# A change to a kernel

A Trainium2 kernel in Tile. Each change is traced through the code before it is run; then its result is given, and at the end why.

## The inputs

From the reference program:

~~~python
D_MODEL = 1024
BATCH = 1
SEQ = 512
DEPTH = 1
GLA_HEADS = 4
GLA_DK = 128
GLA_DV = 128
GLA_RANK = 16
GLA_TAU = 16.0
GLA_CHUNK = 64
CONV_CH = D_MODEL // 2
CONV_K = 3
SWA_Q_HEADS = 8
SWA_KV_HEADS = 2
SWA_HEAD_DIM = 64
SWA_WINDOW = 128
D_FF = 2816
FFN_CONV_K = 3
N_BRANCH = 3
EPS = 1e-6
MIX_SIZES = (
    GLA_HEADS * GLA_DK,
    GLA_HEADS * GLA_DK,
    GLA_HEADS * GLA_DV,
    GLA_HEADS * GLA_DV,
    GLA_RANK,
    CONV_CH,
    CONV_CH,
    CONV_CH,
    SWA_Q_HEADS * SWA_HEAD_DIM,
    SWA_KV_HEADS * SWA_HEAD_DIM,
    SWA_KV_HEADS * SWA_HEAD_DIM,
    N_BRANCH * D_MODEL,
)
D_IN_TOTAL = sum(MIX_SIZES)
DEPTH_2 = 2
ATTN_HEADS = 8
ATTN_HEAD_DIM = 64
ATTN_WIDTH = ATTN_HEADS * ATTN_HEAD_DIM
IDX_HEADS = 4
IDX_HEAD_DIM = 64
MAX_TOPK = 256
Q_BLOCK = 128
HGRN_HEADS = 4
HGRN_KEY_DIM = 128
HGRN_VAL_DIM = 128
HGRN_F_WIDTH = HGRN_HEADS * HGRN_KEY_DIM
HGRN_WIDTH = HGRN_HEADS * HGRN_VAL_DIM
HGRN_CHUNK = 64
D_FF_2 = -(-8 * D_MODEL // (3 * 256)) * 256
def setup_inputs(seed=0):
    out = dict(first_inputs(seed))
    for name, value in second_inputs(seed + 1).items():
        if name != "x":
            out[name + "_2"] = value
    return out
def setup_inputs(seed=0):
    import zlib
    import numpy as np
    out = dict(_drawn_inputs(seed))
    spreads = {}
    factors = {'gla_b_alpha': 8.0,
     'gla_norm_g': 7.172,
     'swa_sinks': 8.0,
     'g_ffn': 3.686,
     'norm_mix_2': 5.458,
     'norm_ffn_2': 4.767,
     'q_norm_2': 8.0,
     'k_norm_2': 8.0,
     'hgrn_norm_2': 8.0,
     'hgrn_lower_bound_2': 6.152}
    for name, (base, spread) in spreads.items():
        noise = np.random.default_rng([zlib.crc32(name.encode()), seed]).standard_normal(out[name].shape)
        drawn = base * np.exp(spread * noise) if base else spread * noise
        out[name] = __import__('jax').numpy.asarray(drawn.astype(out[name].dtype))
    for name, factor in factors.items():
        out[name] = (out[name] * factor).astype(out[name].dtype)
    return out
~~~

## The kernel

This version passes the check below. Parts that the changes do not touch are left out, as marked.

~~~python
import math
from contextlib import ExitStack
import numpy as np
import concourse.bass as bass
import concourse.tile as tile
from concourse import mybir
from concourse._compat import with_exitstack
F32 = mybir.dt.float32
F32R = mybir.dt.float32r
I32 = mybir.dt.int32
U8 = mybir.dt.uint8
AF = mybir.ActivationFunctionType
OP = mybir.AluOpType
AX = mybir.AxisListType
P = 128
T = 512
NT = 4
KD = 8
KF = 22
EPS = 1e-6
NEG = -1e30
UNSEEN = -2e38
TAKEN = -3e38
VEC = {}
# ... lines 25 to 30 left out
NVEC = _n
CST = {}
# ... lines 33 to 36 left out
NCST = _n
LEVELS = (32, 16, 8, 4, 2, 1)
def constants():
    c = np.zeros((P, NCST), np.float32)
    def put(name, a):
        c[:, CST[name][0]:CST[name][1]] = a
    i = np.arange(P)[:, None]
    j = np.arange(P)[None, :]
    put("ident", i == j)
    put("inv", np.float32(10000.0) ** (-np.arange(0, 64, 2, dtype=np.float32) / np.float32(64)))
    k = np.arange(2 * P)[None, :]
    dist = P + i - k
# ... lines 49 to 52 left out
    for h in LEVELS:
        n = np.repeat(np.arange(64 // h), h)[None, :]
        m.append((i // (2 * h) == n) & (i % (2 * h) < h))
    return c, np.concatenate(m, axis=1).astype(np.float32)
class Builder:
    def __init__(self, ctx, tc, A):
        self.tc = tc
        self.nc = tc.nc
        self.A = A
        pool = lambda name, **kw: ctx.enter_context(tc.tile_pool(name=name, **kw))
        self.cp = pool("consts", bufs=1)
        self.hp = pool("resid", bufs=1)
        self.wp = pool("weights", bufs=3)
        self.xp = pool("acts", bufs=1)
        self.bp = pool("work", bufs=1)
        self.sp = pool("small", bufs=1)
        self.pp = pool("psum", bufs=4, space=bass.MemoryType.PSUM)
        self.count = 0
        self.mixing()
        self.dbg = {}
    def t(self, name, dtype=F32, shape=None):
        return self.bp.tile(shape or [P, T], dtype, name=name, tag="t", bufs=self.NB)
    NB = 45
    NU = 8
    def mixing(self):
        self.lows = [self.nc.gpsimd, self.nc.gpsimd, self.nc.vector]
    def feeding(self):
        self.lows = [self.nc.vector]
    def u(self, name, dtype=F32, shape=None):
        return self.bp.tile(shape or [P, T], dtype, name=name, tag="u", bufs=self.NU)
    def small(self, name, n, bufs=3, dtype=F32):
        return self.sp.tile([P, n], dtype, name=name, tag=f"s{n}_{name}", bufs=bufs)
    def mm(self, shape=None):
        return self.pp.tile(shape or [P, T], F32, name="mm", tag="mm", bufs=3)
    def at(self, shape=None):
        return self.pp.tile(shape or [P, T], F32, name="at", tag="at", bufs=5)
    def vec(self, name, i=0):
        a = VEC[name][0] + i
        return self.vecs[:, a:a + 1]
    def cst(self, name):
        a, b = CST[name]
        return self.csts[:, a:b]
    def mul(self, out, a, b, pool=False):
        (self.nc.gpsimd if pool else self.nc.vector).tensor_tensor(out, a, b, op=OP.mult)
    def weights(self, src, n):
        nc = self.nc
        with self.tc.high_priority():
            raw = self.wp.tile([P, n, P], F32, name="wraw", tag="wraw", bufs=3)
            nc.sync.dma_start(raw, src)
            wh = self.wp.tile([P, n, P], F32R, name="whi", tag="whi", bufs=3)
            wl = self.wp.tile([P, n, P], F32R, name="wlo", tag="wlo", bufs=3)
            nc.scalar.copy(wh, raw)
            eng = self.lows[self.count % len(self.lows)]
            self.count += 1
            eng.tensor_tensor(wl, raw, wh.bitcast(F32), op=OP.subtract)
        return wh, wl
    def accumulate(self, ps, w, xs, first=True, last=True):
        wh, wl = w
        n = len(xs)
        for i, (xh, xl) in enumerate(xs):
            self.nc.tensor.matmul(ps, wl[:, i, :], xh, start=first and i == 0, stop=False)
            self.nc.tensor.matmul(ps, wh[:, i, :], xl, start=False, stop=False)
            self.nc.tensor.matmul(ps, wh[:, i, :], xh, start=False, stop=last and i == n - 1)
    def project(self, src, X):
        w = self.first if self.first is not None else self.weights(src, len(X))
        self.first = None
        ps = self.mm()
        self.accumulate(ps, w, X)
        return ps
    def evict(self, out, ps, other=None, scale=None):
        with self.tc.high_priority():
            other = self.rstd if other is None else other
            if scale is None:
                self.nc.vector.tensor_tensor(out, ps, other, op=OP.mult)
            else:
                self.nc.vector.scalar_tensor_tensor(out, ps, scale, other, op0=OP.mult, op1=OP.mult)
        return out
    def project_long(self, src, X):
        ps = self.mm()
        n = len(X)
        for k in range(0, n, 8):
            e = min(k + 8, n)
            self.accumulate(ps, self.weights(src[:, k:e, :], e - k), X[k:e], first=k == 0, last=e == n)
        return ps
    def split(self, x, name, pool=False):
        hi = self.t(name + "h", F32R)
        lo = self.t(name + "l", F32R)
        self.nc.scalar.copy(hi, x)
        (self.nc.gpsimd if pool else self.nc.vector).tensor_sub(lo, x, hi.bitcast(F32))
        return hi, lo
    def scaled(self, ps, name, pool=None):
        o = self.t(name)
        self.evict(o, ps)
        return o
    def rsqrt(self, v, n):
        nc = self.nc
        y = self.small("rsq_y", n)
        w = self.small("rsq_w", n)
        nc.vector.tensor_scalar(y.bitcast(I32), v.bitcast(I32), -0.5, 1597463007.0, op0=OP.mult, op1=OP.add)
        for _ in range(3):
            nc.vector.tensor_tensor(w, v, y, op=OP.mult)
            nc.vector.scalar_tensor_tensor(w, w, -0.5, y, op0=OP.mult, op1=OP.mult)
            nc.vector.scalar_tensor_tensor(y, w, 1.5, y, op0=OP.add, op1=OP.mult)
        return y
    def transpose4(self, src, dst, idx=None):
        ps = self.at([P, NT, P])
        for t in range(NT):
            self.nc.tensor.transpose(ps[:, t, :], src[:, t * P:(t + 1) * P], self.ident)
        if dst is not None:
            self.nc.scalar.copy(dst, ps)
        return ps
    def sum_squares(self, pieces):
        ps = self.at([P, NT, 2])
        n = len(pieces)
        for t in range(NT):
            for i, a in enumerate(pieces):
                self.nc.tensor.matmul(ps[:, t, :], a[:, t * P:(t + 1) * P], self.ones[:, 0:2],
                                      start=i == 0, stop=i == n - 1)
        return ps[:, :, 0]
    def broadcast(self, col, name):
        nc = self.nc
        dg = self.u("diag", shape=[P, NT, P])
        for t in range(NT):
            nc.vector.tensor_scalar(dg[:, t, :], self.ident, col[:, t:t + 1], None, op0=OP.mult)
        ps = self.at()
        nc.tensor.matmul(ps, self.ones, dg.rearrange("p t q -> p (t q)"), start=True, stop=True)
        o = self.u(name) if name == "rstd1" else self.xp.tile([P, T], F32, name=name, tag="rstd", bufs=1)
        nc.scalar.copy(o, ps)
        return o
    def squares(self, h, acc, d, name):
        nc = self.nc
        if d == 0:
            nc.scalar.activation(acc, h, AF.Square)
            return None
        sq = self.u("sq")
        nc.scalar.activation(sq, h, AF.Square)
        if d < KD - 1:
            nc.gpsimd.tensor_tensor(acc, acc, sq, op=OP.add)
            return None
        return sq
    def make_x(self, d, h, g):
        nc = self.nc
        hi = self.xp.tile([P, T], F32R, name="xh", tag="xh", bufs=KD)
        lo = self.xp.tile([P, T], F32R, name="xl", tag="xl", bufs=KD)
        nc.scalar.activation(hi, h, AF.Copy, scale=g)
        nc.vector.scalar_tensor_tensor(lo, h, g, hi.bitcast(F32), op0=OP.mult, op1=OP.subtract)
        return hi, lo
    def normed(self, gname, update):
        nc = self.nc
        acc = self.u("acc")
        X = []
# ... lines 204 to 212 left out
    def normed_twice(self, g1, g2, update):
        nc = self.nc
        acc = self.u("acc")
        acc2 = self.u("acc2")
        X = []
# ... lines 218 to 241 left out
    def setup(self):
        nc, A, cp = self.nc, self.A, self.cp
        self.vecs = cp.tile([P, NVEC], F32, name="vecs")
        self.csts = cp.tile([P, NCST], F32, name="csts")
        self.ident = self.cst("ident")
        self.ones = cp.tile([P, P], F32, name="ones")
        self.h = [self.hp.tile([P, T], F32, name=f"h{d}") for d in range(KD)]
# ... lines 249 to 256 left out
    def late_setup(self):
        nc, A, cp = self.nc, self.A, self.cp
        self.masks = cp.tile([P, NT * 640], U8, name="masks")
        for a, n in ((0, P), (P, P)) + tuple((2 * P + 64 * i, 64) for i in range(6)):
            if a in (0, 2 * P):
                m = self.u("mask")
                b, w = a, min(2 * P if a == 0 else 6 * 64, T)
                nc.sync.dma_start(m[:, 0:w], A["masks"][:, a:a + w])
            nc.vector.tensor_copy(self.masks[:, NT * a:NT * (a + n)].rearrange("p (t c) -> p t c", t=NT),
                                  m[:, None, a - b:a - b + n].to_broadcast([P, NT, n]))
        self.pos = cp.tile([P, NT], I32, name="pos")
        nc.sync.dma_start(self.pos, A["pos"])
        self.sink = cp.tile([P, 8], F32, name="sink")
        nc.sync.dma_start(self.sink, A["rows"][:, 512:520])
    def log_sigmoid(self, x, name):
        nc = self.nc
        a = self.u(name + "a")
        nc.scalar.activation(a, x, AF.Abs)
        nc.scalar.activation(a, a, AF.Sigmoid)
        nc.scalar.activation(a, a, AF.Ln)
        o = self.t(name)
        nc.vector.scalar_tensor_tensor(o, x, 0.0, a, op0=OP.min, op1=OP.add)
        return o
    def chunk(self, ap, n=NT):
        return ap.rearrange("p (n c) -> p n c", n=n)
    def level(self, B, q, k, h, escale):
# ... lines 283 to 285 left out
        D = self.u("lvd")
# ... lines 287 to 291 left out
        X = self.u("lvx")
# ... lines 293 to 298 left out
    def level64(self, B, q, k, escale, AT):
        nc = self.nc
        X = self.level(B, q, k, 64, escale)
        ps = self.at([P, NT, 64])
        for t in range(NT):
            nc.tensor.matmul(ps[0:64, t, :], X[:, t * P:t * P + 64], X[:, t * P + 64:(t + 1) * P],
                             start=True, stop=True)
        nc.vector.tensor_copy(self.chunk(AT)[0:64, :, 64:P], ps[0:64])
    def recurrence(self, B, q, k, v, AT, escale, gcols, gate, name):
        nc = self.nc
        E = self.u("rE")
# ... lines 310 to 314 left out
        D = self.u("rD")
# ... lines 316 to 325 left out
        S = self.u("rS", shape=[P, NT - 1, P])
# ... lines 327 to 338 left out
        nc.vector.reduce_sum(ss, sq, axis=AX.X)
        nc.vector.tensor_scalar(ss, ss, 1.0 / P, EPS, op0=OP.mult, op1=OP.add)
        r = self.rsqrt(ss, NT)
        on = self.u("ron", shape=[P, NT, P])
# ... lines 343 to 347 left out
    def gla_head(self, B, q, k, v, gate, name):
        nc = self.nc
        AT = self.t("AT")
        nc.gpsimd.memset(AT, 0.0)
        n = 8
        D = self.u("gD")
        nc.vector.tensor_tensor(self.chunk(D, n), self.chunk(B, n),
                                self.chunk(B, n)[:, :, 31:32].to_broadcast([P, n, 64]), op=OP.subtract)
        E = self.u("gE")
# ... lines 357 to 366 left out
    def hgrn_head(self, B, q, k, v, gate, name):
        nc = self.nc
        AT = self.t("AT")
        nc.gpsimd.memset(AT, 0.0)
        ps = self.at([P, NT, P])
        for t in range(NT):
            nc.tensor.matmul(ps[:, t, :], k[:, t * P:(t + 1) * P], q[:, t * P:(t + 1) * P], start=True, stop=True)
        nc.vector.copy_predicated(AT, self.masks[:, T:2 * T], ps.rearrange("p n c -> p (n c)"))
        self.level64(B, q, k, 1.0, AT)
        for i, h in enumerate(LEVELS):
            X = self.level(B, q, k, h, 1.0)
            ps = self.at([P, NT, 64])
            m = 64 // h
            for t in range(NT):
                rhs = X[:, t * P:(t + 1) * P].rearrange("p (n s r) -> p n s r", n=m, s=2)[:, :, 1, :]
                nc.tensor.matmul(ps[:, t, :].rearrange("p (n r) -> p n r", n=m), X[:, t * P:(t + 1) * P], rhs,
                                 start=True, stop=True)
            n = T // (2 * h)
            out = AT.rearrange("p (n s r) -> p n s r", n=n, s=2)[:, :, 1, :]
            mk = self.masks[:, 2 * T + i * 256:2 * T + (i + 1) * 256].rearrange("p (n r) -> p n r", n=n)
            nc.vector.copy_predicated(out, mk, ps.rearrange("p t (n r) -> p (t n) r", n=m))
        return self.recurrence(B, q, k, v, AT, 1.0, None, gate, name)
    def scan(self, x, name):
        o = self.t(name)
        for t in range(NT):
            c = slice(t * P, (t + 1) * P)
            self.nc.vector.tensor_tensor_scan(o[:, c], self.ones, x[:, c], 0.0, op0=OP.mult, op1=OP.add)
        return o
    def tokens(self, ps, name):
        nc = self.nc
        d = self.u(name + "d")
        self.evict(d, ps)
        o = self.t(name, shape=[P, NT, P])
        self.transpose4(d, o)
        return o
    def probs_to_out(self, heads, den, vs, name):
        nc = self.nc
    def first_mix(self, X):
        nc, A = self.nc, self.A
        W = A["w_in"]
        it = iter(range(W.shape[0]))
        proj = lambda: self.project(W[next(it)], X)
        self.late_setup()
        sq = [self.evict(self.t("sq"), proj(), scale=0.125) for _ in range(4)]
        sk = self.scaled(proj(), "sk")
        sv = self.tokens(proj(), "sv")
        bias = [self.t("alibi", shape=[P, 2, 2 * P]) for _ in range(4)]
        for m in range(4):
            for s in range(2):
                nc.gpsimd.tensor_scalar(bias[m][:, s, :], self.cst("dist"), 2.0 ** -(2 * m + s + 1), None, op0=OP.mult)
        nsink = self.cp.tile([P, 8], F32, name="nsink")
        sink = self.sink
        nc.vector.tensor_scalar(nsink, sink, -1.0, None, op0=OP.mult)
        oT = [[self.t("so") for _ in range(4)] for _ in range(1)][0]
        for n in range(NT):
            w = P if n == 0 else 2 * P
            nm = self.small("nm", 8)
            Ls = {}
            for m2 in (0, 2):
                ps = [self.at([P, 2, 2 * P]) for _ in range(2)]
                L = [self.u("sL", shape=[P, 2, 2 * P]) for _ in range(2)]
                for m in range(2):
                    for s in range(2):
                        r = slice(64 * s, 64 * s + 64)
                        nc.tensor.matmul(ps[s][:, m, 0:w], sq[m2 + m][r, n * P:(n + 1) * P],
                                         sk[r, (n + 1) * P - w:(n + 1) * P], start=True, stop=True)
                for m in range(2):
                    for s in range(2):
                        hd = m2 + m + 4 * s
                        Ls[hd] = L[s][:, m, 0:w]
                        nc.vector.tensor_tensor_reduce(Ls[hd], ps[s][:, m, 0:w], bias[hd // 2][:, hd % 2, 2 * P - w:],
                                                       -1.0, 3e38, op0=OP.add, op1=OP.min, accum_out=nm[:, hd:hd + 1])
            nc.vector.tensor_tensor(nm, nm, nsink, op=OP.min)
            den = self.small("den", 8)
            es = self.small("es", 8)
            nc.vector.tensor_tensor(es, nm, sink, op=OP.add)
            nc.scalar.activation(es, es, AF.Exp)
            o = self.at([P, 8, 64])
            for h2 in range(0, 8, 2):
                pt = self.at([P, 2, 2, P])
                for s in range(2):
                    hd = h2 + s
                    nc.scalar.activation(Ls[hd], Ls[hd], AF.Exp, scale=-1.0,
                                         bias=nm[:, hd:hd + 1], accum_out=den[:, hd:hd + 1])
                    for kb in range(w // P):
                        nc.tensor.transpose(pt[:, s, kb, :], Ls[hd][:, kb * P:(kb + 1) * P], self.ident)
                PT = self.u("sPT", shape=[P, 2, 2, P])
                nc.scalar.copy(PT[:, :, 0:w // P, :], pt[:, :, 0:w // P, :])
                for s in range(2):
                    hd = h2 + s
                    for kb in range(w // P):
                        nc.tensor.matmul(o[:, hd, :], PT[:, s, kb, :],
# ... lines 459 to 461 left out
            nc.vector.reciprocal(den, den)
            on = self.u("son", shape=[P, 8, 64])
            nc.vector.tensor_tensor(on, o, den[:, :, None].to_broadcast([P, 8, 64]), op=OP.mult)
            ps = self.transpose4(on.rearrange("p n c -> p (n c)"), None)
            for m in range(4):
                nc.scalar.copy(oT[m][:, n * P:(n + 1) * P], ps[:, m, :])
        yswa = [self.split(oT[m], "ys") for m in range(4)]
        self.dump("yswa", [a for a, b in yswa])
        walpha = self.t("walpha")[0:16, :]
        nc.sync.dma_start(walpha, A["walpha"])
        ga = self.evict(self.t("ga"), proj())
        B, ygla = [], []
        for hd in range(4):
            ps = self.at()
            nc.tensor.matmul(ps, walpha[:, hd * P:(hd + 1) * P], ga[0:16, :], start=True, stop=True)
            x = self.u("alpha")
            nc.vector.tensor_scalar(x, ps, self.vec("b_alpha", hd), None, op0=OP.add)
            B.append(self.scan(self.log_sigmoid(x, "loga"), f"B{hd}"))
        for hd in range(4):
            k = self.scaled(proj(), "gk")
            q = self.evict(self.t("gq"), proj(), scale=128 ** -0.5)
            v = self.tokens(proj(), "gv")
            g = self.scaled(proj(), "gr")
            nc.scalar.activation(g, g, AF.Silu)
            nc.gpsimd.tensor_scalar(g, g, self.vec("gla_g", hd), None, op0=OP.mult)
            ygla.append(self.gla_head(B[hd], q, k, v, g, "yg"))
        self.dump("ygla", [a for a, b in ygla])
        yconv = []
        for c in range(4):
            cx = self.u("cx")
            self.evict(cx, proj())
            cc = self.u("cc")
            self.evict(cc, proj())
            nc.gpsimd.tensor_tensor(cc, cc, cx, op=OP.mult)
            y = self.conv(cc, [self.vec("conv_w", 4 * i + c) for i in range(3)], self.u("cy"))
            cb = self.u("cb")
            self.evict(cb, proj())
            nc.gpsimd.tensor_tensor(y, y, cb, op=OP.mult)
            yconv.append(self.split(y, "yc"))
        self.dump("yconv", [a for a, b in yconv])
        M = self.merge(W, it, X, A["w_mo"], [ygla, yconv, yswa], 5)
        return M
    def conv(self, x, w, y):
        nc = self.nc
        nc.scalar.activation(y, x, AF.Copy, scale=w[2])
        nc.vector.scalar_tensor_tensor(y[:, 1:], x[:, :T - 1], w[1], y[:, 1:], op0=OP.mult, op1=OP.add)
        nc.vector.scalar_tensor_tensor(y[:, 2:], x[:, :T - 2], w[0], y[:, 2:], op0=OP.mult, op1=OP.add)
        return y
    def gates(self, W, it, X, n):
        G = []
        for i in range(n):
            g = self.evict(self.t("gate"), self.project(W[next(it)], X))
            self.nc.scalar.activation(g, g, AF.Sigmoid)
            G.append(g)
        return G
    def merge(self, W, it, X, WO, ys, ahead):
        nc = self.nc
        n = len(ys)
        G = [self.gates(W, it, X, n) for _ in range(ahead)]
        M = []
        for m in range(KD):
            if m + ahead < KD:
                G.append(self.gates(W, it, X, n))
            for i in range(n):
                self.evict(G[m][i], self.project(WO[m, i], ys[i]), G[m][i])
            for i in range(1, n):
                nc.gpsimd.tensor_tensor(G[m][0], G[m][0], G[m][i], op=OP.add)
            M.append(self.split(G[m][0], "mg"))
        return M
    def residual(self, src, X):
        def update(d):
            ps = self.project_long(src[d], X)
            with self.tc.high_priority():
                self.nc.vector.tensor_tensor(self.h[d], self.h[d], ps, op=OP.add)
        return update
    def first_ffn(self, X):
        nc, W = self.nc, self.A["w_up"]
        acts = []
        for j in range(KF):
            ab = []
            for s in range(2):
                y = self.u("up")
                self.evict(y, self.project(W[2 * j + s], X))
                ab.append(self.conv(y, [self.vec("ffn_conv", 44 * i + KF * s + j) for i in range(3)],
                                    self.u("cy") if s else self.u("cy")))
            nc.scalar.activation(ab[0], ab[0], AF.Silu)
            nc.gpsimd.tensor_tensor(ab[0], ab[0], ab[1], op=OP.mult)
            acts.append(self.split(ab[0], "act"))
        return acts
    def second_ffn(self, l, X):
        nc, W = self.nc, self.A["w_ffn_in"][l]
        acts = []
        for j in range(KF):
            g = self.u("fg")
            self.evict(g, self.project(W[2 * j], X))
            nc.scalar.activation(g, g, AF.Silu)
            nc.gpsimd.tensor_tensor(g, g, self.rstd, op=OP.mult)
            a = self.u("act")
            self.evict(a, self.project(W[2 * j + 1], X), g)
            acts.append(self.split(a, "act"))
        return acts
    def rope_tables(self):
        nc, cp = self.nc, self.cp
        posf = cp.tile([P, NT], F32, name="posf")
        nc.vector.tensor_copy(posf, self.pos)
        self.cos2 = cp.tile([P, NT, 64], F32, name="cos2")
        self.sin2 = cp.tile([P, NT, 64], F32, name="sin2")
        ang = self.u("ang")[:, 0:P]
        n = self.u("angn")[:, 0:P]
        r = self.u("angr")[:, 0:P]
        for t in range(NT):
            nc.vector.tensor_scalar(ang[:, t * 32:(t + 1) * 32], self.cst("inv"), posf[:, t:t + 1], None, op0=OP.mult)
        big = 1.5 * 2.0 ** 23
        two_pi = 2 * math.pi
        c1 = 6.28125
        c2 = float(np.round((two_pi - c1) * 2.0 ** 21) / 2.0 ** 21)
        c3 = two_pi - c1 - c2
        r3 = r.rearrange("p (t j) -> p t j", t=NT)
        for turn in (0.0, 0.25):
            nc.vector.tensor_scalar(n, ang, 1.0 / two_pi, turn, op0=OP.mult, op1=OP.add)
            nc.vector.tensor_scalar(n, n, big, None, op0=OP.add)
            nc.vector.tensor_scalar(n, n, -big, None, op0=OP.add)
            nc.vector.scalar_tensor_tensor(r, n, -c1, ang, op0=OP.mult, op1=OP.add)
            nc.vector.scalar_tensor_tensor(r, n, -c2, r, op0=OP.mult, op1=OP.add)
            nc.vector.scalar_tensor_tensor(r, n, -c3, r, op0=OP.mult, op1=OP.add)
            if turn:
                nc.vector.tensor_scalar(r, r, math.pi / 2, None, op0=OP.add)
            nc.vector.tensor_scalar(r, r, 3.1415925, -3.1415925, op0=OP.min, op1=OP.max)
            nc.scalar.activation(r, r, AF.Sin)
            if turn:
                nc.vector.tensor_copy(self.cos2[:, :, 0:32], r3)
                nc.vector.tensor_copy(self.cos2[:, :, 32:64], r3)
            else:
                nc.vector.tensor_scalar(self.sin2[:, :, 0:32], r3, -1.0, None, op0=OP.mult)
                nc.vector.tensor_copy(self.sin2[:, :, 32:64], r3)
    def bounds(self):
# ... lines 598 to 600 left out
        c = lambda name: self.cp.tile([P, 4], F32, name=name)
# ... lines 602 to 621 left out
    def rope(self, x, C, S, heads, out):
        nc = self.nc
        xv = x.rearrange("p (h d) -> p h d", d=64)
        o = self.u("rope1", shape=[P, heads, 64])
        o2 = self.u("rope2", shape=[P, heads, 64])
        b = lambda a, n: a[:, None, :].to_broadcast([P, heads, n])
        nc.gpsimd.tensor_tensor(o, xv, b(C, 64), op=OP.mult)
        nc.vector.tensor_tensor(o2[:, :, 0:32], xv[:, :, 32:64], b(S[:, 0:32], 32), op=OP.mult)
        nc.vector.tensor_tensor(o2[:, :, 32:64], xv[:, :, 0:32], b(S[:, 32:64], 32), op=OP.mult)
        nc.gpsimd.tensor_tensor(out, o, o2, op=OP.add)
    def attention_inputs(self, proj, table, name):
        nc = self.nc
        d = [self.scaled(proj(), name + "d") for _ in range(4)]
        xs = []
        ss = self.small(name + "ss", 32, bufs=2)
        for t in range(NT):
            ps = self.at()
            for m in range(4):
                nc.tensor.transpose(ps[:, m * P:(m + 1) * P], d[m][:, t * P:(t + 1) * P], self.ident)
# ... lines 641 to 643 left out
            nc.scalar.activation(sq, ps.rearrange("p (h d) -> p h d", d=64), AF.Square)
            nc.vector.reduce_sum(ss[:, t * 8:(t + 1) * 8], sq, axis=AX.X)
            xs.append(x)
        nc.vector.tensor_scalar(ss, ss, 1.0 / 64, EPS, op0=OP.mult, op1=OP.add)
        r = self.rsqrt(ss, 32)
        outs = []
        for t in range(NT):
            o = self.u("aro", shape=[P, 8, 64])
            self.rope(xs[t], table[0][:, t, :], table[1][:, t, :], 8, o)
            nc.vector.tensor_tensor(o, o, r[:, t * 8:(t + 1) * 8, None].to_broadcast([P, 8, 64]), op=OP.mult)
            ps = self.transpose4(o.rearrange("p h d -> p (h d)"), None)
            outs.append(ps)
            yield t, ps
    def second_mix(self, l, X):
        nc, A = self.nc, self.A
        W = A["w_in2"][l]
        it = iter(range(W.shape[0]))
        proj = lambda: self.project(W[next(it)], X)
        tabs = []
        rows = self.u("rows")
        nc.sync.dma_start(rows[:, 0:256], A["rows"][:, l * 256:(l + 1) * 256])
        for s, sc in ((0, 0.125), (1, 1.0)):
            base = s * 128
            C = self.sp.tile([P, NT, 64], F32, name="tabC", tag=f"tabC{s}", bufs=1)
            S = self.sp.tile([P, NT, 64], F32, name="tabS", tag=f"tabS{s}", bufs=1)
            g = rows[:, base:base + 64]
            gs = rows[:, base + 64:base + 128]
            nc.vector.scalar_tensor_tensor(C, self.cos2, sc, g[:, None, :].to_broadcast([P, NT, 64]), op0=OP.mult, op1=OP.mult)
            nc.vector.scalar_tensor_tensor(S, self.sin2, sc, gs[:, None, :].to_broadcast([P, NT, 64]), op0=OP.mult, op1=OP.mult)
            tabs.append((C, S))
        idx = [self.scaled(proj(), "idx") for _ in range(3)]
        ikT = self.t("ikT")
        iqT = [self.t("iqT", shape=[P, 2, P]) for _ in range(NT)]
        iw = self.small("iw", 16, bufs=2)
        for t in range(NT):
            ps = self.at([P, 3, P])
            for m in range(3):
                nc.tensor.transpose(ps[:, m, :], idx[m][:, t * P:(t + 1) * P], self.ident)
# ... lines 682 to 686 left out
            self.rope(xf[:, 0:320], self.cos2[:, t, :], self.sin2[:, t, :], 5, o[:, 0:5, :])
            nc.gpsimd.tensor_copy(o[:, 5, :], o[:, 4, :])
            of = o.rearrange("p h d -> p (h d)")
            ps = self.at([P, 3, P])
            for m in range(3):
                nc.tensor.transpose(ps[:, m, :], of[:, m * P:(m + 1) * P], self.ident)
# ... lines 693 to 727 left out
        av = [self.tokens(proj(), "av") for _ in range(4)]
        oT = [self.t("ao") for _ in range(4)]
        for i in range(NT):
            w = (i + 1) * P
            o = self.at([P, 8, 64])
            den = self.small("aden", 8)
            nm = self.small("anm", 8)
            for hd in range(8):
                r = slice(64 * (hd % 2), 64 * (hd % 2) + 64)
                ps = self.at()
                nc.tensor.matmul(ps[:, 0:w], qT[i][r, hd // 2, :], kT[hd // 2][r, 0:w], start=True, stop=True)
                L = self.u("aL")
                nc.vector.tensor_tensor_reduce(L[:, 0:w], ps[:, 0:w], bias[i][:, 0:w], -1.0, 3e38,
                                               op0=OP.add, op1=OP.min, accum_out=nm[:, hd:hd + 1])
                nc.scalar.activation(L[:, 0:w], L[:, 0:w], AF.Exp, scale=-1.0, bias=nm[:, hd:hd + 1],
                                     accum_out=den[:, hd:hd + 1])
                pt = self.at([P, NT, P])
                for kb in range(i + 1):
                    nc.tensor.transpose(pt[:, kb, :], L[:, kb * P:(kb + 1) * P], self.ident)
                PT = self.u("aPT", shape=[P, NT, P])
# ... lines 748 to 751 left out
            nc.vector.reciprocal(den, den)
            on = self.u("aon", shape=[P, 8, 64])
            nc.vector.tensor_tensor(on, o, den[:, :, None].to_broadcast([P, 8, 64]), op=OP.mult)
            ps = self.transpose4(on.rearrange("p n c -> p (n c)"), None)
            for m in range(4):
                nc.scalar.copy(oT[m][:, i * P:(i + 1) * P], ps[:, m, :])
        yattn = [self.split(oT[m], "ya") for m in range(4)]
        self.dump(f"yattn{l}", [a for a, b in yattn])
        yh = []
        for hd in range(4):
            x = self.evict(self.u("hf"), proj())
            k = self.t("hk")
            nc.scalar.activation(k, x, AF.Sigmoid, scale=-1.0)
            lf = self.log_sigmoid(x, "hlf")
            if l:
# ... lines 767 to 771 left out
                nc.scalar.activation(d, d, AF.Abs)
                nc.scalar.activation(d, d, AF.Sigmoid)
                nc.scalar.activation(d, d, AF.Ln)
                nc.gpsimd.tensor_tensor(lf, lf, d, op=OP.subtract)
            B = self.scan(lf, "hB")
            q = self.scaled(proj(), "hq")
            nc.scalar.activation(q, q, AF.Silu)
            v = self.tokens(proj(), "hv")
            g = self.scaled(proj(), "hg")
            nc.scalar.activation(g, g, AF.Silu)
            nc.gpsimd.tensor_scalar(g, g, self.vec("hgrn_norm", l), None, op0=OP.mult)
            yh.append(self.hgrn_head(B, q, k, v, g, "yh"))
        self.dump(f"yh{l}", [a for a, b in yh])
        return self.merge(W, it, X, A["w_po"][l], [yattn, yh], 8)
    def dump(self, name, tiles):
        if name in self.dbg:
            for i, a in enumerate(tiles):
                self.nc.sync.dma_start(self.dbg[name][i], a.bitcast(F32) if a.dtype != F32 else a)
    def build(self, out):
        nc, A = self.nc, self.A
        self.setup()
        X = self.normed("g_mix", lambda d: None)
        M = self.first_mix(X)
        X = self.normed("g_ffn", self.residual(A["w_o"], M))
# ... lines 796 to 798 left out
        self.feeding()
        acts = self.first_ffn(X)
        X = self.normed_twice("g_final", "norm_mix0", self.residual(A["w_down"], acts))
        self.dump("h2", self.h)
        for l in range(2):
            self.mixing()
            M = self.second_mix(l, X)
            X = self.normed(f"norm_ffn{l}", self.residual(A["w_out"][l], M))
            self.dump(f"h3{l}", self.h)
            self.feeding()
            acts = self.second_ffn(l, X)
            up = self.residual(A["w_ffn_out"][l], acts)
            if l == 0:
                X = self.normed("norm_mix1", up)
            else:
                for d in range(KD):
                    up(d)
                    nc.sync.dma_start(out[d], self.h[d])
@with_exitstack
def model(ctx: ExitStack, tc: tile.TileContext, A, out, dbg=None):
    b = Builder(ctx, tc, A)
    b.dbg = dbg or {}
    b.build(out)
def column_tiles(w):
    k, n = w.shape
    return np.ascontiguousarray(w.reshape(k // P, P, n // P, P).transpose(2, 1, 0, 3))
def lay_out(x, g_mix, w_in, gla_w_alpha, gla_b_alpha, gla_norm_g, conv_w, swa_sinks, w_gla_o, w_conv_o,
            w_swa_o, w_o, g_ffn, w_up, ffn_conv_w, w_down, g_final, positions_2, w_in_2, w_proj_attn_2,
            w_proj_hgrn_2, w_out_2, norm_mix_2, norm_ffn_2, q_norm_2, k_norm_2, hgrn_norm_2,
            hgrn_lower_bound_2, w_ffn_in_2, w_ffn_out_2):
    a = {}
    a["xT"] = np.ascontiguousarray(x[0].T.reshape(KD, P, T))
    w = w_in[0]
    off = np.cumsum([0, 512, 512, 512, 512, 16, 512, 512, 512, 512, 128, 128, 3072])
    gq, gk, gv, gr, ga, cx, cb, cc, sq, sk, sv, gates = [w[:, off[i]:off[i + 1]] for i in range(12)]
    pad = lambda z: np.concatenate([z, np.zeros((z.shape[0], -z.shape[1] % P), z.dtype)], axis=1)
    heads = sq.reshape(1024, 2, 4, 64).transpose(0, 2, 1, 3).reshape(1024, 512)
    part = lambda z, i: z[:, i * P:(i + 1) * P]
    cols = [heads, sk, sv, pad(ga)] + [part(z, i) for i in range(4) for z in (gk, gq, gv, gr)]
    for c in range(4):
        cols += [part(cx, c), part(cc, c), part(cb, c)]
    for m in range(KD):
        cols += [part(gates, KD * i + m) for i in range(3)]
    a["w_in"] = column_tiles(np.concatenate(cols, axis=1))
    a["w_mo"] = np.ascontiguousarray(np.stack([column_tiles(z[0]) for z in (w_gla_o, w_conv_o, w_swa_o)], axis=1))
    a["w_o"] = column_tiles(w_o[0])
    pairs = lambda z: column_tiles(z).reshape(2, KF, P, KD, P).transpose(1, 0, 2, 3, 4).reshape(2 * KF, P, KD, P)
    a["w_up"] = np.ascontiguousarray(pairs(w_up[0]))
    a["w_down"] = column_tiles(w_down[0])
    off = np.cumsum([0, 512, 512, 512, 256, 64, 4, 512, 512, 512, 512, 1024, 1024])
    ws = []
    for l in range(2):
        w = w_in_2[l]
        aq, ak, av, iq, ik, iw, hq, hf, hi, hg, ga, gb = [w[:, off[i]:off[i + 1]] for i in range(12)]
        cols = [iq, pad(np.concatenate([ik, iw], axis=1))]
        cols += [ak, aq, av] + [part(z, i) for i in range(4) for z in (hf, hq, hi, hg)]
        for m in range(KD):
            cols += [part(ga, m), part(gb, m)]
        ws.append(column_tiles(np.concatenate(cols, axis=1)))
    a["w_in2"] = np.stack(ws)
    a["w_po"] = np.stack([np.stack([column_tiles(w_proj_attn_2[l]), column_tiles(w_proj_hgrn_2[l])], axis=1)
                          for l in range(2)])
    a["w_out"] = np.stack([column_tiles(w_out_2[l]) for l in range(2)])
    a["w_ffn_in"] = np.stack([pairs(w_ffn_in_2[l]) for l in range(2)])
    a["w_ffn_out"] = np.stack([column_tiles(w_ffn_out_2[l]) for l in range(2)])
    cols = lambda z: z.reshape(-1, P).T
    a["vecs"] = np.concatenate([cols(z) for z in (
        g_mix[0], g_ffn[0], g_final, norm_mix_2[0], norm_mix_2[1], norm_ffn_2[0], norm_ffn_2[1], gla_b_alpha[0],
        gla_norm_g[0], conv_w[0], ffn_conv_w[0], hgrn_norm_2, hgrn_lower_bound_2[0], hgrn_lower_bound_2[1])], axis=1)
    rows = []
    for l in range(2):
        for z in (q_norm_2[l], k_norm_2[l]):
            rows += [z, z[32:], z[:32]]
    a["rows"] = np.repeat(np.concatenate(rows + [swa_sinks[0]])[None, :], P, axis=0)
    a["walpha"] = gla_w_alpha[0]
    a["pos"] = positions_2.reshape(NT, P).T
    a["csts"], a["masks"] = constants()
    return {k: np.ascontiguousarray(z) for k, z in a.items()}
def kernel(**inputs):
    import concourse.bacc as _bacc
    from concourse.bass_utils import run_bass_kernel_spmd as _run
    arrays = lay_out(**{k: np.asarray(z) for k, z in inputs.items()})
    nc = _bacc.Bacc("TRN2", target_bir_lowering=False, num_devices=1)
    A = {k: nc.dram_tensor(f"in_{k}", z.shape, mybir.dt.from_np(z.dtype), kind="ExternalInput").ap()
         for k, z in arrays.items()}
    out = nc.dram_tensor("out_0", (KD, P, T), F32, kind="ExternalOutput").ap()
    with tile.TileContext(nc) as tc:
        model(tc, A, out)
    r = _run(nc, [{f"in_{k}": z for k, z in arrays.items()}], core_ids=[0])
    y = r.results[0]["out_0"].reshape(KD * P, T)
    return np.ascontiguousarray(y.T)[None]
~~~

## The check

Each version is built for the chip and then run in the instruction-level simulator with its race detector on. The run must end, and the outputs must be finite and agree with the reference within bounds. A version can fail by a data race, a semaphore race, a deadlock, NaN or inf, wrong values, a read of memory that it has not written, or a refusal by the build. The simulator fills memory that was never written with NaN and refuses most reads of bytes that still belong to an earlier tile. Tile gives a tile its slot at its first write; tiles of one tag take their slots in the order in which the code first writes them, while other ready work may be reordered; a deadlock over slots is found when the kernel is built. The race detector takes semaphore waits and drains, with what follows from them, as order. Queue order serves between TensorE's matmuls and transposes, except in the row-tile case below; on another engine it does not order a compute instruction's write after an earlier compute instruction's read, whatever the distance. It also counts as data races, when nothing orders them, two engines on one PSUM bank and 32-partition quadrant, reads included; two matmuls from different row tiles of one tiling mode into one bank and quadrant; and two Pool instructions in which different Q7 cores both read or both write the same 16 partitions, the cores being counted from each operand's start partition. A wait on an engine's compute instruction covers its earlier compute instructions. Most reads of SBUF or PSUM bytes last written under another tensor's name are refused, padding included.

## Change 1, to the kernel above

~~~diff
--- before.py
+++ after.py
@@ -1,5 +1,5 @@
 import math
-from contextlib import ExitStack
+from contextlib import ExitStack, contextmanager
 import numpy as np
 import concourse.bass as bass
 import concourse.tile as tile
@@ -68,24 +68,30 @@
         self.sp = pool("small", bufs=1)
         self.pp = pool("psum", bufs=4, space=bass.MemoryType.PSUM)
         self.count = 0
+        self.lane = "h"
         self.mixing()
         self.dbg = {}
     def t(self, name, dtype=F32, shape=None):
-        return self.bp.tile(shape or [P, T], dtype, name=name, tag="t", bufs=self.NB)
-    NB = 45
-    NU = 8
+        return self.bp.tile(shape or [P, T], dtype, name=name, tag="t", bufs=self.SLOTS["t"])
+    SLOTS = {"t": 33, "g": 8, "h": 6, "a": 6}
+    BANKS = {"h": 2, "a": 3}
+    @contextmanager
+    def on(self, lane):
+        old, self.lane = self.lane, lane
+        yield
+        self.lane = old
     def mixing(self):
         self.lows = [self.nc.gpsimd, self.nc.gpsimd, self.nc.vector]
     def feeding(self):
         self.lows = [self.nc.vector]
     def u(self, name, dtype=F32, shape=None):
-        return self.bp.tile(shape or [P, T], dtype, name=name, tag="u", bufs=self.NU)
+        return self.bp.tile(shape or [P, T], dtype, name=name, tag="u" + self.lane, bufs=self.SLOTS[self.lane])
     def small(self, name, n, bufs=3, dtype=F32):
         return self.sp.tile([P, n], dtype, name=name, tag=f"s{n}_{name}", bufs=bufs)
     def mm(self, shape=None):
         return self.pp.tile(shape or [P, T], F32, name="mm", tag="mm", bufs=3)
     def at(self, shape=None):
-        return self.pp.tile(shape or [P, T], F32, name="at", tag="at", bufs=5)
+        return self.pp.tile(shape or [P, T], F32, name="at", tag="p" + self.lane, bufs=self.BANKS[self.lane])
     def vec(self, name, i=0):
         a = VEC[name][0] + i
         return self.vecs[:, a:a + 1]
@@ -134,9 +140,10 @@
             e = min(k + 8, n)
             self.accumulate(ps, self.weights(src[:, k:e, :], e - k), X[k:e], first=k == 0, last=e == n)
         return ps
-    def split(self, x, name, pool=False):
-        hi = self.t(name + "h", F32R)
-        lo = self.t(name + "l", F32R)
+    def split(self, x, name, pool=False, alloc=None):
+        alloc = alloc or self.t
+        hi = alloc(name + "h", F32R)
+        lo = alloc(name + "l", F32R)
         self.nc.scalar.copy(hi, x)
         (self.nc.gpsimd if pool else self.nc.vector).tensor_sub(lo, x, hi.bitcast(F32))
         return hi, lo
@@ -401,11 +408,8 @@
         return o
     def probs_to_out(self, heads, den, vs, name):
         nc = self.nc
-    def first_mix(self, X):
+    def swa(self, proj):
         nc, A = self.nc, self.A
-        W = A["w_in"]
-        it = iter(range(W.shape[0]))
-        proj = lambda: self.project(W[next(it)], X)
         self.late_setup()
         sq = [self.evict(self.t("sq"), proj(), scale=0.125) for _ in range(4)]
         sk = self.scaled(proj(), "sk")
@@ -436,13 +440,15 @@
                         Ls[hd] = L[s][:, m, 0:w]
                         nc.vector.tensor_tensor_reduce(Ls[hd], ps[s][:, m, 0:w], bias[hd // 2][:, hd % 2, 2 * P - w:],
                                                        -1.0, 3e38, op0=OP.add, op1=OP.min, accum_out=nm[:, hd:hd + 1])
-            nc.vector.tensor_tensor(nm, nm, nsink, op=OP.min)
+                for s in range(2):
+                    pr = slice(m2 + 4 * s, m2 + 4 * s + 2)
+                    nc.vector.tensor_tensor(nm[:, pr], nm[:, pr], nsink[:, pr], op=OP.min)
             den = self.small("den", 8)
             es = self.small("es", 8)
             nc.vector.tensor_tensor(es, nm, sink, op=OP.add)
             nc.scalar.activation(es, es, AF.Exp)
             o = self.at([P, 8, 64])
-            for h2 in range(0, 8, 2):
+            for h2 in (0, 4, 2, 6):
                 pt = self.at([P, 2, 2, P])
                 for s in range(2):
                     hd = h2 + s
@@ -465,7 +471,14 @@
             ps = self.transpose4(on.rearrange("p n c -> p (n c)"), None)
             for m in range(4):
                 nc.scalar.copy(oT[m][:, n * P:(n + 1) * P], ps[:, m, :])
-        yswa = [self.split(oT[m], "ys") for m in range(4)]
+        return [self.split(oT[m], "ys") for m in range(4)]
+    def first_mix(self, X):
+        nc, A = self.nc, self.A
+        W = A["w_in"]
+        it = iter(range(W.shape[0]))
+        proj = lambda: self.project(W[next(it)], X)
+        with self.on("a"):
+            yswa = self.swa(proj)
         self.dump("yswa", [a for a, b in yswa])
         walpha = self.t("walpha")[0:16, :]
         nc.sync.dma_start(walpha, A["walpha"])
@@ -499,41 +512,48 @@
             nc.gpsimd.tensor_tensor(y, y, cb, op=OP.mult)
             yconv.append(self.split(y, "yc"))
         self.dump("yconv", [a for a, b in yconv])
-        M = self.merge(W, it, X, A["w_mo"], [ygla, yconv, yswa], 5)
-        return M
+        acc = self.merge(A["w_gate"][1], X, A["w_mo"][1], yconv, None, 2, False)
+        acc = self.merge(A["w_gate"][2], X, A["w_mo"][2], yswa, acc, 2, False)
+        return self.merge(A["w_gate"][0], X, A["w_mo"][0], ygla, acc, 7, True)
     def conv(self, x, w, y):
         nc = self.nc
         nc.scalar.activation(y, x, AF.Copy, scale=w[2])
         nc.vector.scalar_tensor_tensor(y[:, 1:], x[:, :T - 1], w[1], y[:, 1:], op0=OP.mult, op1=OP.add)
         nc.vector.scalar_tensor_tensor(y[:, 2:], x[:, :T - 2], w[0], y[:, 2:], op0=OP.mult, op1=OP.add)
         return y
-    def gates(self, W, it, X, n):
-        G = []
-        for i in range(n):
-            g = self.evict(self.t("gate"), self.project(W[next(it)], X))
-            self.nc.scalar.activation(g, g, AF.Sigmoid)
-            G.append(g)
-        return G
-    def merge(self, W, it, X, WO, ys, ahead):
-        nc = self.nc
-        n = len(ys)
-        G = [self.gates(W, it, X, n) for _ in range(ahead)]
-        M = []
+    def gate(self, src, X):
+        g = self.bp.tile([P, T], F32, name="gate", tag="g", bufs=self.SLOTS["g"])
+        self.evict(g, self.project(src, X))
+        self.nc.scalar.activation(g, g, AF.Sigmoid)
+        return g
+    def merge(self, W, X, WO, y, acc, ahead, last):
+        nc = self.nc
+        G = [self.gate(W[m], X) for m in range(ahead)]
+        out = []
         for m in range(KD):
             if m + ahead < KD:
-                G.append(self.gates(W, it, X, n))
-            for i in range(n):
-                self.evict(G[m][i], self.project(WO[m, i], ys[i]), G[m][i])
-            for i in range(1, n):
-                nc.gpsimd.tensor_tensor(G[m][0], G[m][0], G[m][i], op=OP.add)
-            M.append(self.split(G[m][0], "mg"))
-        return M
+                G.append(self.gate(W[m + ahead], X))
+            g = G[m] if acc else self.t("acc")
+            self.evict(g, self.project(WO[m], y), G[m])
+            if acc:
+                nc.gpsimd.tensor_tensor(acc[m], acc[m], g, op=OP.add)
+                g = acc[m]
+            out.append(self.split(g, "mg") if last else g)
+        return out
     def residual(self, src, X):
         def update(d):
             ps = self.project_long(src[d], X)
             with self.tc.high_priority():
                 self.nc.vector.tensor_tensor(self.h[d], self.h[d], ps, op=OP.add)
         return update
+    def act(self, j, x):
+        if 2 * j + 2 <= self.SLOTS["t"]:
+            return self.split(x, "act")
+        if 2 * j + 2 <= self.SLOTS["t"] // 2 * 2 + self.SLOTS["g"]:
+            return self.split(x, "act", alloc=lambda name, dtype: self.bp.tile(
+                [P, T], dtype, name=name, tag="g", bufs=self.SLOTS["g"]))
+        with self.on("a"):
+            return self.split(x, "act", alloc=self.u)
     def first_ffn(self, X):
         nc, W = self.nc, self.A["w_up"]
         acts = []
@@ -546,7 +566,7 @@
                                     self.u("cy") if s else self.u("cy")))
             nc.scalar.activation(ab[0], ab[0], AF.Silu)
             nc.gpsimd.tensor_tensor(ab[0], ab[0], ab[1], op=OP.mult)
-            acts.append(self.split(ab[0], "act"))
+            acts.append(self.act(j, ab[0]))
         return acts
     def second_ffn(self, l, X):
         nc, W = self.nc, self.A["w_ffn_in"][l]
@@ -558,7 +578,7 @@
             nc.gpsimd.tensor_tensor(g, g, self.rstd, op=OP.mult)
             a = self.u("act")
             self.evict(a, self.project(W[2 * j + 1], X), g)
-            acts.append(self.split(a, "act"))
+            acts.append(self.act(j, a))
         return acts
     def rope_tables(self):
         nc, cp = self.nc, self.cp
@@ -654,11 +674,8 @@
             ps = self.transpose4(o.rearrange("p h d -> p (h d)"), None)
             outs.append(ps)
             yield t, ps
-    def second_mix(self, l, X):
+    def dsa(self, l, proj):
         nc, A = self.nc, self.A
-        W = A["w_in2"][l]
-        it = iter(range(W.shape[0]))
-        proj = lambda: self.project(W[next(it)], X)
         tabs = []
         rows = self.u("rows")
         nc.sync.dma_start(rows[:, 0:256], A["rows"][:, l * 256:(l + 1) * 256])
@@ -755,7 +772,14 @@
             ps = self.transpose4(on.rearrange("p n c -> p (n c)"), None)
             for m in range(4):
                 nc.scalar.copy(oT[m][:, i * P:(i + 1) * P], ps[:, m, :])
-        yattn = [self.split(oT[m], "ya") for m in range(4)]
+        return [self.split(oT[m], "ya") for m in range(4)]
+    def second_mix(self, l, X):
+        nc, A = self.nc, self.A
+        W = A["w_in2"][l]
+        it = iter(range(W.shape[0]))
+        proj = lambda: self.project(W[next(it)], X)
+        with self.on("a"):
+            yattn = self.dsa(l, proj)
         self.dump(f"yattn{l}", [a for a, b in yattn])
         yh = []
         for hd in range(4):
@@ -782,7 +806,8 @@
             nc.gpsimd.tensor_scalar(g, g, self.vec("hgrn_norm", l), None, op0=OP.mult)
             yh.append(self.hgrn_head(B, q, k, v, g, "yh"))
         self.dump(f"yh{l}", [a for a, b in yh])
-        return self.merge(W, it, X, A["w_po"][l], [yattn, yh], 8)
+        acc = self.merge(A["w_gate2"][l, 0], X, A["w_po"][l, 0], yattn, None, 2, False)
+        return self.merge(A["w_gate2"][l, 1], X, A["w_po"][l, 1], yh, acc, 7, True)
     def dump(self, name, tiles):
         if name in self.dbg:
             for i, a in enumerate(tiles):
@@ -837,26 +862,25 @@
     cols = [heads, sk, sv, pad(ga)] + [part(z, i) for i in range(4) for z in (gk, gq, gv, gr)]
     for c in range(4):
         cols += [part(cx, c), part(cc, c), part(cb, c)]
-    for m in range(KD):
-        cols += [part(gates, KD * i + m) for i in range(3)]
     a["w_in"] = column_tiles(np.concatenate(cols, axis=1))
-    a["w_mo"] = np.ascontiguousarray(np.stack([column_tiles(z[0]) for z in (w_gla_o, w_conv_o, w_swa_o)], axis=1))
+    a["w_gate"] = column_tiles(gates).reshape(3, KD, P, KD, P)
+    a["w_mo"] = np.stack([column_tiles(z[0]) for z in (w_gla_o, w_conv_o, w_swa_o)])
     a["w_o"] = column_tiles(w_o[0])
     pairs = lambda z: column_tiles(z).reshape(2, KF, P, KD, P).transpose(1, 0, 2, 3, 4).reshape(2 * KF, P, KD, P)
     a["w_up"] = np.ascontiguousarray(pairs(w_up[0]))
     a["w_down"] = column_tiles(w_down[0])
     off = np.cumsum([0, 512, 512, 512, 256, 64, 4, 512, 512, 512, 512, 1024, 1024])
-    ws = []
+    ws, gs = [], []
     for l in range(2):
         w = w_in_2[l]
         aq, ak, av, iq, ik, iw, hq, hf, hi, hg, ga, gb = [w[:, off[i]:off[i + 1]] for i in range(12)]
         cols = [iq, pad(np.concatenate([ik, iw], axis=1))]
         cols += [ak, aq, av] + [part(z, i) for i in range(4) for z in (hf, hq, hi, hg)]
-        for m in range(KD):
-            cols += [part(ga, m), part(gb, m)]
         ws.append(column_tiles(np.concatenate(cols, axis=1)))
+        gs.append(np.stack([column_tiles(ga), column_tiles(gb)]))
     a["w_in2"] = np.stack(ws)
-    a["w_po"] = np.stack([np.stack([column_tiles(w_proj_attn_2[l]), column_tiles(w_proj_hgrn_2[l])], axis=1)
+    a["w_gate2"] = np.stack(gs)
+    a["w_po"] = np.stack([np.stack([column_tiles(w_proj_attn_2[l]), column_tiles(w_proj_hgrn_2[l])])
                           for l in range(2)])
     a["w_out"] = np.stack([column_tiles(w_out_2[l]) for l in range(2)])
     a["w_ffn_in"] = np.stack([pairs(w_ffn_in_2[l]) for l in range(2)])
~~~

### Trace

1. The diff, in order.
- Import, `self.lane`, `SLOTS`, `BANKS`, `on`: tag "t" goes from 45 to 33 slots, "u" (8) becomes "uh" (6) and "ua" (6), and a new tag "g" gets 8. PSUM "at" (5) becomes "ph" (2) and "pa" (3).
- `split`: an optional allocator.
- `swa`: split out of `first_mix`, run in lane "a"; the min with `nsink` is taken per column pair; the head pairs run 0, 4, 2, 6.
- `merge`/`gate`: one branch at a time, gates in "g", sums in `acc`.
- `act`: FFN activations spread over "t", "g" and "ua".
- `dsa`: split out of `second_mix`, lane "a".
- Host: `w_gate`, `w_gate2`, and reordered `w_mo`, `w_po`.

2. Space. Every slot of "t", "g", "uh" and "ua" is at most 512 4-byte elements, 2048 bytes per partition. Before: 45 + 8 = 53 slots. After: 33 + 8 + 6 + 6 = 53. PSUM: mm 3 + ph 2 + pa 3 = 8 banks, as 3 + 5 was. Both totals are unchanged.

3. New names. `self.lane = "h"` is set before any tile is made. `on("a")` restores the old lane after the body, including on the `return` in `act`. `attention_inputs` is a generator and takes the lane current when it is advanced; its table and outputs belong to `dsa`, which returns a finished list inside `with self.on("a")`. `NB` and `NU` have no remaining use in the printed lines.

4. Do 33 "t" slots hold `first_mix`? In `swa`: sq 4, sk 1, sv 1, alibi 4, so 4 = 14; the eight yswa tiles raise this to at most 22. At GLA head 3, on the printed lines: yswa 8, ygla 6, the last B, k/q/v/g 4, AT 1, the new pair 2 = 22, with some loga/walpha/ga tiles earlier instead. After conv: 8 + 8 + 8 = 24.
First merge: `g = G[m] if acc else self.t("acc")` adds 8, giving 32 of 33. Second merge adds no "t" tile, and yconv is dead. Third merge: ygla 8 + acc 8 + mg 16 = 32. It fits even with no acc tile released early.

5. Does the `second_mix` merge fit? yattn 8 + yh 8 + acc 8 = 24; then yh 8 + acc 8 + mg 16 = 32. The printed "t" tiles of `dsa` (ikT 1, iqT 4, av 4, ao 4, idx 3 that die early, d 4 that die early) leave room; the remaining allocations lie in omitted lines.

6. Gate slots. With `ahead` 2, m=0 holds gates 0, 1, 2; at m=5 gate 7 is made; at m=7 none is added. At most 3 are live. With `ahead` 7: seven gates, then at m=0 `G.append(self.gate(W[m + ahead], X))` adds index 7, making 8 of 8. At m=1, 1 + 7 = 8 is not below KD. Can a gate's evict wait for a slot whose holder waits for an mm bank behind it? A holder from the previous merge is released by that merge's WO projection, whose mm tile precedes this gate's in code order. The Pool add then needs only `acc[m]`, already written. No cycle.

7. The merge arithmetic. In the first merge `acc` is None, so `acc[m]` = ps · G[m] is a full write before any read. Later `evict(g, ..., G[m])` runs in place with one PSUM input and one SBUF input, legal on VectorE. `acc[m] += g` on Pool touches SBUF only. The final split reads the sum after it, a tracked dependency. The sum becomes (conv + swa) + gla; only fp32 rounding moves.

8. Host layouts. `column_tiles(gates)` is (24, 128, 8, 128), and the reshape to (3, 8, 128, 8, 128) sends tile 8i + m to [i, m], matching the former `KD * i + m`. Branch indices 1, 2, 0 pair conv, swa, gla in both `w_gate` and `w_mo`. `WO[m]` is [128, 4, 128], and each y has 4 pairs. `w_gate2` is (2, 2, 8, 128, 8, 128); [l, 0] is ga with attention and [l, 1] is gb with HGRN. `w_in` and `w_in2` lose only their trailing gate columns, so the projections before them keep their indices.

9. The `nsink` slices. For m2=0, hd = m + 4s gives 0, 1, 4, 5; slices are 0:2 and 4:6. For m2=2 they are 2:4 and 6:8. Each pair is written by its reductions before the min, and `es` reads all eight after both trips. `den` gains all its columns before the reciprocal, whatever the pair order.

10. Banks in `swa`: three. For n=0, m2=0 takes two, m2=2 takes the third and then a released one; then pt for pair 0, then `o` at its first matmul, then pt for pair 4. `o` stays and two banks rotate. A pt needs only an earlier pt copied by ScalarE, so it frees. `transpose4` takes a bank once `o` is read out. Row tiles 0 and 64 still go to separate tiles `ps[s]`, so to separate banks; by the Trainium skill's PSUM page different row tiles cannot access the same bank at the same time.
Are the head-pair groups in `o` hurt by the new order? The start flags lie in an omitted matmul tail. The printed part addresses `o[:, hd, :]`, disjoint columns, with each head's kb loop complete before the next.

11. "ua" slots in `swa`. Four sL tiles, then sPT: five, six with a second. Pair 0 reads only L[0] (heads 0 and 1), pair 4 only L[1]; so L[0] is released after its transposes and the third PT has a slot. That is what the reordered loop buys. `son` follows. For n=1 the L tiles come after `son`. It drains.

12. "ua" in `attention_inputs`, where `xs` is kept for four t. Its tag is omitted. Suppose "ua": x0 to x3 are 4, rope1 and rope2 make 6. Does `out` need a seventh? Its first write is the last add in `rope`; by then all three reads of x0 are issued and need only rope1 and rope2, so x0's slot comes free. Even that case moves. In the dense attention loop aL, aPT and aon are short-lived, and `o`, `ps`, `pt` make three banks. The indexer's own tiles are omitted.

13. Lane "h". Conv uses cx, cc, cy, cb: 4 of 6. `first_ffn` uses two up and two cy: 4. HGRN's printed level products use one at-bank each. `recurrence` and `normed_twice` are partly omitted; their printed tiles number rE, rD, rS, ron, and acc, acc2, with the rest unseen.

14. `act`. 2j+2 ≤ 33 holds for j = 0..15: 32 "t" tiles. 2j+2 ≤ 32 + 8 holds for j = 16..19: 8 "g" tiles. j = 20, 21: 4 of 6 "ua" tiles. No live act is asked to give up its slot. M's 16 tiles die in the residual, which must finish before the norm feeding these projections. The next `dsa` may prefetch `rows` into a spare "ua" slot; its later tiles wait on X, hence on the down projection, which needs no "ua" slot. No cycle.

15. Weighing. Counts, layouts and orders close on printed lines. The riskiest access is the sL/sPT rotation with six slots, closed by `for h2 in (0, 4, 2, 6)`; next is `acc` at 32 of 33. A slot deadlock inside omitted lane bodies remains the residual risk. The forecast is that it will pass.

Verdict before the run: it passes the check (chance of passing: 77 in 100).

### Result

The version passed the check.

## Why change 1 passed

A near version deadlocked:

~~~text
DeadlockException: Deadlock detected!
Tile mgl_2958 (needed by I-2960, InstTensorTensor from kernel.py::148) is waiting for a slot of tag 't' of pool 'work' (bufs=41); all of that tag's slots are held by gate_2283, gate_2385, gate_2419, gate_2453, gate_2487, gate_2521, gate_2555, gate_2589, gate_2623, gate_2657, gate_2691, gate_2725, gate_2759, gate_2793, gate_2827, gate_2861, mgh_2957, ych_1952, ych_2061, ych_2170, ych_2279, ycl_1953, ycl_2062, ycl_2171, ycl_2280, ygh_1144, ygh_1377, ygh_1610, ygh_1843, ygl_1145, ygl_1378, ygl_1611, ygl_1844, ysh_804, ysh_808, ysh_812, ysh_816, ysl_805, ysl_809, ysl_813, ysl_817.
[cut]
~~~

From that version to this one (the hunks that bear on the fault; 5 others are left out):

~~~diff
--- before.py
+++ after.py
@@ -74,5 +74,5 @@
     def t(self, name, dtype=F32, shape=None):
         return self.bp.tile(shape or [P, T], dtype, name=name, tag="t", bufs=self.SLOTS["t"])
-    SLOTS = {"t": 41, "h": 6, "a": 6}
+    SLOTS = {"t": 33, "g": 8, "h": 6, "a": 6}
     BANKS = {"h": 2, "a": 3}
     @contextmanager
@@ -513,6 +513,7 @@
             yconv.append(self.split(y, "yc"))
         self.dump("yconv", [a for a, b in yconv])
-        M = self.merge(W, it, X, A["w_mo"], [ygla, yconv, yswa], 5)
-        return M
+        acc = self.merge(A["w_gate"][1], X, A["w_mo"][1], yconv, None, 2, False)
+        acc = self.merge(A["w_gate"][2], X, A["w_mo"][2], yswa, acc, 2, False)
+        return self.merge(A["w_gate"][0], X, A["w_mo"][0], ygla, acc, 7, True)
     def conv(self, x, w, y):
         nc = self.nc
@@ -521,25 +522,23 @@
         nc.vector.scalar_tensor_tensor(y[:, 2:], x[:, :T - 2], w[0], y[:, 2:], op0=OP.mult, op1=OP.add)
         return y
-    def gates(self, W, it, X, n):
-        G = []
-        for i in range(n):
-            g = self.evict(self.t("gate"), self.project(W[next(it)], X))
-            self.nc.scalar.activation(g, g, AF.Sigmoid)
-            G.append(g)
-        return G
-    def merge(self, W, it, X, WO, ys, ahead):
-        nc = self.nc
-        n = len(ys)
-        G = [self.gates(W, it, X, n) for _ in range(ahead)]
-        M = []
+    def gate(self, src, X):
+        g = self.bp.tile([P, T], F32, name="gate", tag="g", bufs=self.SLOTS["g"])
+        self.evict(g, self.project(src, X))
+        self.nc.scalar.activation(g, g, AF.Sigmoid)
+        return g
+    def merge(self, W, X, WO, y, acc, ahead, last):
+        nc = self.nc
+        G = [self.gate(W[m], X) for m in range(ahead)]
+        out = []
         for m in range(KD):
             if m + ahead < KD:
-                G.append(self.gates(W, it, X, n))
-            for i in range(n):
-                self.evict(G[m][i], self.project(WO[m, i], ys[i]), G[m][i])
-            for i in range(1, n):
-                nc.gpsimd.tensor_tensor(G[m][0], G[m][0], G[m][i], op=OP.add)
-            M.append(self.split(G[m][0], "mg"))
-        return M
+                G.append(self.gate(W[m + ahead], X))
+            g = G[m] if acc else self.t("acc")
+            self.evict(g, self.project(WO[m], y), G[m])
+            if acc:
+                nc.gpsimd.tensor_tensor(acc[m], acc[m], g, op=OP.add)
+                g = acc[m]
+            out.append(self.split(g, "mg") if last else g)
+        return out
     def residual(self, src, X):
         def update(d):
~~~

The place most likely to break was tag "t" during the merge. The near version kept gates, branch outputs and merged pairs there, with 41 slots. Its message lists 24 branch tiles (yc, yg, ys, eight each), 16 gates and `mgh_2957`: 41. By the old code, m=0 has 6 × 3 = 18 gates written. `G[0][1]` and `G[0][2]` are released by the Pool adds, leaving 16. `mgl_2958` needs a 42nd slot. `G[0][0]` (likely `gate_2283`) cannot go, because the waiting subtract in `split` reads it; the branch tiles are needed until m=7.

Now gates go to `tag="g"` and one branch is merged at a time. With `g = G[m] if acc else self.t("acc")`, "t" holds 24 branch tiles + 8 acc = 32 in the first merge. The last holds at most ygla 8 + acc 8 + mg 16 = 32 of 33, even if no acc tile is freed early. In "g", `ahead` 7 needs 7 + 1 = 8 of 8.

The deciding rules come from the message and the check's text: a tile gets its slot at first write, tiles of one tag take their slots in the order in which the code first writes them, and a slot whose last reader itself waits for that tag cannot free until another slot of the tag does.

On a chip. No chip run of this version is shown, and a pass in the simulator leaves that open.

The trace in hindsight. The forecast was right. Step 4 decided it, with step 6 for "g"; its counts of 32 and 8 recount.
Step 11 is false in "That is what the reordered loop buys". Each head pair reads exactly one sL tile in either order (pair 2 reads the first tile of m2=2), so the order 0, 2, 4, 6 also frees one tile per pair. Step 15 repeats it in "closed by `for h2 in (0, 4, 2, 6)`". The release after each pair's transposes is what closes that rotation.
Step 12 rests on a guessed tag; steps 5 and 13 lean partly on omitted lines. The pass settles those slot doubts for the build.

To carry over. When gates, branch outputs and results share one Tile tag, count the tiles live at each output pair, including a source that the waiting instruction itself still reads. After splitting the tags, recount each merge at its peak.
